# A change to a kernel

A Trainium2 kernel in Tile. Each change is traced through the code before it is run; then its result is given, and at the end why.

## The inputs

From the reference program:

~~~python
D_MODEL = 1024
BATCH = 1
SEQ = 1024
DEPTH = 1
CHUNK = 64
N_ATTN_HEADS = 8
HEAD_DIM = 64
ATTN_WIDTH = N_ATTN_HEADS * HEAD_DIM
CONV_GROUPS = 8
CONV_WIDTH_CH = 512
CONV_K = 3
Q_BLOCK = 128
FFN_HIDDEN = int(math.ceil(8 * D_MODEL / 3 / 256) * 256)
RMS_EPS = 1e-6
_COLS = [ATTN_WIDTH, ATTN_WIDTH, ATTN_WIDTH, N_ATTN_HEADS,
         CONV_WIDTH_CH, CONV_WIDTH_CH, CONV_WIDTH_CH,
         D_MODEL, D_MODEL]
IN_COLS = sum(_COLS)
_SPLITS = list(np.cumsum(_COLS)[:-1])
kernel_name = "hybrid_shortconv_fox_sandwich_block"
_drawn_inputs = setup_inputs
def setup_inputs(seed: int = 0) -> dict:
    key = jax.random.key(seed)
    ks = jax.random.split(key, 12)
    f32 = jnp.float32
    def nrm(k, shape, fan_in):
        return jax.random.normal(k, shape, f32) * (fan_in ** -0.5)
    def gain(k):
        return 1.0 + 0.05 * jax.random.normal(k, (DEPTH, D_MODEL), f32)
    return {
        "x": jax.random.normal(ks[0], (BATCH, SEQ, D_MODEL), f32),
        "norm_mix_pre": gain(ks[1]),
        "norm_mix_post": gain(ks[2]),
        "w_in": nrm(ks[3], (DEPTH, D_MODEL, IN_COLS), D_MODEL),
        "b_f": 2.0 + 0.5 * jax.random.normal(ks[4], (DEPTH, N_ATTN_HEADS), f32),
        "conv_w": nrm(ks[5], (DEPTH, CONV_K, CONV_WIDTH_CH), CONV_K),
        "w_branch": nrm(ks[6], (DEPTH, 2, ATTN_WIDTH, D_MODEL), ATTN_WIDTH),
        "w_out": nrm(ks[7], (DEPTH, D_MODEL, D_MODEL), D_MODEL),
        "norm_ffn_pre": gain(ks[8]),
        "norm_ffn_post": gain(ks[9]),
        "w_gate_up": nrm(ks[10], (DEPTH, D_MODEL, 2 * FFN_HIDDEN), D_MODEL),
        "w_down": nrm(ks[11], (DEPTH, FFN_HIDDEN, D_MODEL), FFN_HIDDEN),
    }
def setup_inputs(seed=0):
    import zlib
    import numpy as np
    out = dict(_drawn_inputs(seed))
    spreads = {}
    factors = {}
    for name, (base, spread) in spreads.items():
        noise = np.random.default_rng([zlib.crc32(name.encode()), seed]).standard_normal(out[name].shape)
        drawn = base * np.exp(spread * noise) if base else spread * noise
        out[name] = __import__('jax').numpy.asarray(drawn.astype(out[name].dtype))
    for name, factor in factors.items():
        out[name] = (out[name] * factor).astype(out[name].dtype)
    return out
~~~

## The kernel

This version passes the check below. Parts that the changes do not touch are left out, as marked.

~~~python
from collections import defaultdict, deque
from contextlib import ExitStack
from types import SimpleNamespace
import concourse.bass as bass
import concourse.tile as tile
from concourse import mybir
from concourse.masks import make_identity, make_upper_triangular
from concourse._compat import with_exitstack
F32 = mybir.dt.float32
F32R = mybir.dt.float32r
AF = mybir.ActivationFunctionType
ALU = mybir.AluOpType
PSUM = bass.MemoryType.PSUM
DRAM = bass.MemoryType.DRAM
P = 128
S = 1024
# ... lines 17 to 19 left out
NC = 512
# ... lines 21 to 35 left out
NPRE = 11
B11, B21, B22, T1, T2, T3, T4 = range(7)
A11, A12, A22, S2, S3, S4, S1 = range(7)
# ... lines 39 to 55 left out
):
    n1, n2 = slice(0, NC), slice(NC, S)
    engines = ("tensor", "vector", "scalar", "gpsimd", "sync")
    strict = [()]
    class InOrder:
        def __init__(self, name):
            self.name, self.engine = name, getattr(bass_nc, name)
        def __getattr__(self, name):
            def call(*args, **kw):
                ins = getattr(self.engine, name)(*args, **kw)
                if self.name in strict[0] and ins is not None:
# ... lines 67 to 79 left out
    def pool(name, bufs=1, side="left", space=None):
        kw = dict(name=name, bufs=bufs)
        if space is not DRAM:
            kw["reuse_waits"] = "tile"
        if space is not None:
# ... lines 85 to 92 left out
    def add(o, a, b):
        nc.vector.tensor_tensor(o, a, b, op=ALU.add)
# ... lines 95 to 102 left out
    def ahead(call, by=80):
        with tc.high_priority(offset=by):
            call()
    def copy(o, a):
        nc.scalar.activation(o, a, AF.Copy)
    def split(hi, lo, src):
        copy(hi, src)
# ... lines 110 to 116 left out
    cpool, _ = pool("const")
    stat, _ = pool("stat", 4, side="right")
    stat.tile([P, 56], F32, name="pad", bufs=1)
    dpool, _ = pool("dram", space=DRAM)
# ... lines 121 to 125 left out
    a_dram = {
        o: [dpool.tile([2, P, NC], F32, name=f"a_dram{o}{g}") for g in range(NG)]
        for o in ("A11", "A12", "A22", "S1", "S2", "S3", "S4")
    }
    pre_dram = [dpool.tile([2, P, NC], F32, name=f"pre_dram{f}") for f in range(NPRE)]
# ... lines 131 to 144 left out
    def bcast_row(row, p, by=None, **kw):
# ... lines 146 to 150 left out
    def rms_scale(ssq, rest=None, tile_=st_tile, w=1):
        return rms_finish(*rms_root(ssq, rest, tile_, w), tile_, w)
    def rms_root(ssq, rest=None, tile_=st_tile, w=1):
        va, sq = (tile_(n, w) for n in ("va", "sq"))
        eps = -0.5 * EPS if rest is None else rest[1]
        nc.vector.tensor_scalar(va, ssq, -0.5 / D, eps, op0=ALU.mult, op1=ALU.add)
        if rest is None:
            nc.scalar.activation(sq, va, AF.Sqrt, scale=-2.0)
        else:
            nc.scalar.activation(sq, ssq, AF.Sqrt, scale=1.0 / D, bias=rest[0])
# ... lines 161 to 173 left out
    def z_tile(name, dt=F32, w=S):
        return zp.tile([P, S], dt, tag="z", name=name, bufs=2)[:, :w]
# ... lines 176 to 206 left out
    for _ in range(4):
# ... lines 208 to 226 left out
    for _ in range(33):
        nc.tensor.transpose(spin[:, 0, :], ident, ident)
    def split_wv(k, halves="hl"):
        wr = wrs[k].rearrange("p (n c) -> p n c", n=2)
        if "h" in halves:
            copy(wvh[:, k], wr)
# ... lines 233 to 240 left out
    def norm_rest(st, xt, hn, rs):
        for c in (n1, n2) if st < 2 else (slice(0, D),):
# ... lines 243 to 258 left out
    def upper(st, tps):
        ss = slice(st * P, (st + 1) * P)
        ops = [tuple(t[:, :, ss] for t in b) for b in (hB11, hB21)]
        def rest():
            for q in range(2):
                copy(hraw[:, 4 * q : 4 * q + 4, ss], tps[q])
        return ops, rest
    def turn(st, hn):
# ... lines 267 to 269 left out
        if st < 4:
            ops, rest = upper(st, tps)
            for op, tp in zip(ops, tps):
                split(*op, tp)
            return ops, rest
# ... lines 275 to 280 left out
        copy(b12, tps[0])
        def rest():
            t12, t34 = (
                z_tile(n).rearrange("p (t k s) -> p t k s", t=2, k=4) for n in ("t12", "t34")
# ... lines 285 to 291 left out
        return [(b12h, b12l), bot], rest
# ... lines 293 to 307 left out
    def v_out(st, pv):
        vs = av.tile([P, VF + 8], F32, tag="vs", name="vs", bufs=2)[:, :VF]
        copy(vs.rearrange("p (n c) -> p n c", n=2), pv[:, :, :HV])
        nc.gpsimd.dma_start(v_dram[st * P : (st + 1) * P, :], vs[:, :AW])
        return lambda: add(ff[:, st, :], vs[:, AW:VF], bf)
    def v_tile(st, ops, first=None):
# ... lines 314 to 324 left out
        if first is not None:
            first()
        v_out(st, pv)()
    def high(op, tp):
        copy(op[0], tp)
    def low(op, tp):
        sub(op[1], tp, f32(op[0]))
    def norm_halves():
        xt = xq.popleft()
        hn = ap.tile([P, D], F32, tag="hn", name="hn", bufs=2)
        sa, sb, rest, neg = (st_tile(n) for n in ("ssq", "nm", "nm", "nm"))
        nc.scalar.activation(hn[:, n1], xt[:, n1], AF.Square, accum_out=sa)
        nc.vector.tensor_tensor_reduce(
            hn[:, n2], xt[:, n2], xt[:, n2], 1.0, 0.0, op0=ALU.mult, op1=ALU.add,
            accum_out=sb,
        )
        nc.vector.tensor_scalar(rest, sb, 1.0 / D, EPS, op0=ALU.mult, op1=ALU.add)
        nc.vector.tensor_scalar(neg, sb, -0.5 / D, -0.5 * EPS, op0=ALU.mult, op1=ALU.add)
        return xt, hn, rms_scale(sa, (rest, neg))
# ... lines 344 to 422 left out
    for st in range(2, ST):
        ops, rest = cur
        if st < 4:
            rest()
# ... lines 427 to 443 left out
        v_tile(st, ops, rest if st + 1 == ST else None)
        if 4 <= st < ST - 1:
            rest()
# ... lines 447 to 452 left out
    wpool, _ = pool("w")
# ... lines 454 to 457 left out
    def wtile(tag, bufs, dt=F32, shape=(P, KT, P)):
        return wpool.tile(list(shape), dt, tag=tag, name=tag, bufs=bufs)
    def raw_t():
        return wtile("raw", 3)
# ... lines 462 to 464 left out
        return wtile("lo", 3, F32R)
# ... lines 466 to 473 left out
    LO, UP = slice(0, 4), slice(4, 8)
    def prep_first(src1, there=None):
        if there is None:
# ... lines 477 to 482 left out
        return dict(A11=(h1[:, LO], l1[:, LO]), A12=(h1[:, UP], l1[:, UP])), r1
    def prep_rest(src2, r1, behind=False, keep=None):
        r2 = raw_t()
        nc.sync.dma_start(r2, kmaj(src2))
        a11, a12, a21, a22 = r1[:, LO], r1[:, UP], r2[:, LO], r2[:, UP]
        sx = wtile("sx", 1)
        s2, s3 = sx[:, LO], sx[:, UP]
        (pinned if behind else lambda call, _: call())(lambda: sub(s3, a11, a21), "vector")
        s1 = a21
        add(s1, a21, a22)
        sub(s2, s1, a11)
# ... lines 494 to 497 left out
        ops = dict(
            S2=(hx[:, LO], lx[:, LO]), S3=(hx[:, UP], lx[:, UP]),
            S1=(h2[:, LO], l2[:, LO]), A22=(h2[:, UP], l2[:, UP]),
        )
        s4 = a12 if keep == "there" else s4_t()
        sub(s4, a12, s2)
        if keep:
            return {**ops, "S4": s4, "raw": r1}
        h4, l4 = s4h_t(), s4l_t()
        split(h4, l4, s4)
        return {**ops, "S4": (h4, l4)}
# ... lines 509 to 515 left out
    def bank(psp, name):
        return psp.tile([P, NC], F32, tag="mm", name=name)
    def prod(ps, w, b, first):
        (ah, al), (bh, bl) = w, b
        kw = {} if first else dict(skip_group_check=True)
        for k in range(4):
            mm3(
                ps,
                (ah[:, k, :], al[:, k, :]),
                (bh[:, k, :], bl[:, k, :]),
                first and k == 0,
                k == 3,
                **kw,
            )
    def t_(tmp, name):
        return tmp.tile([P, NC], F32, tag=name, name=name)
    def strassen_firsts(ws, hb, psp, tmp):
        b1s = [bank(psp, "b1") for _ in ws]
        p1s = [t_(tmp, "c21") for _ in ws]
        for w, b1, p1 in zip(ws, b1s, p1s):
            prod(b1, w["A11"], hb[B11], True)
            copy(p1, b1)
        for w, b1 in zip(ws, b1s):
            prod(b1, w["A12"], hb[B21], False)
        return list(zip(b1s, p1s))
    def strassen(w, hb, psp, tmp, p1=None, mid=None):
        b1 = None
        if p1 is None:
            b1 = bank(psp, "b1")
            prod(b1, w["A11"], hb[B11], True)
            p1 = t_(tmp, "c21")
            copy(p1, b1)
        b2, b3 = bank(psp, "b2"), bank(psp, "b3")
        prod(b2, w["S2"], hb[T2], True)
        c12 = t_(tmp, "c12")
        add(c12, p1, b2)
        prod(b3, w["S1"], hb[T1], True)
        c22 = t_(tmp, "c22")
        add(c22, p1, b3)
        if b1 is not None:
            prod(b1, w["A12"], hb[B21], False)
        prod(b2, w["S3"], hb[T3], False)
        add(c22, c22, b2)
        if mid is not None:
            mid()
        prod(b3, w["S4"], hb[B22], False)
        add(c12, c12, b3)
        prod(b2, w["A22"], hb[T4], False)
        c21 = p1
        add(c21, p1, b2)
        return b1, c12, c21, c22
    class Pairs:
        def __init__(self, srcs, prep=None):
            self.srcs = deque(srcs)
            self.q = deque()
            self.prep = prep or prep_pair
        def more(self):
            if self.srcs and len(self.q) < 2:
                self.q.append(self.prep(*self.srcs.popleft()))
        def get(self, more=True):
            while more and len(self.q) < 2 and self.srcs:
                self.more()
            return self.q.popleft()
# ... lines 579 to 581 left out
    psm, psm_close = pool("psm", 6, space=PSUM)
# ... lines 583 to 590 left out
    pairs = Pairs([(wcols(a), wcols(b)) for _, _, a, b in jobs[2:]])
# ... lines 592 to 618 left out
    def forget_store(logf, pre):
        cps = bank(psm, "cps")[:, : ST * H].rearrange("p (s h) -> p s h", s=ST)
# ... lines 621 to 623 left out
        copy(cs_, cps.rearrange("p s h -> p h s"))
        return cs_
    def forget_turn(cs_):
        ctp = bank(psm, "ctp")[:, :P]
        nc.tensor.transpose(ctp[: H * ST, :], cs_.rearrange("p h s -> p (h s)"), ident)
        cT = t0_.tile([H * ST, P], F32, tag="cT", name="cT")
        copy(cT, ctp[: H * ST, :])
# ... lines 631 to 639 left out
    def k_load(j):
        kl = flat(lo_t()) if j % 2 else z_tile("kl", F32R)
        nc.sync.dma_start(f32(kl), qk_dram[j][1])
        qks[j] = [None, kl]
    def q_load(j):
        qks[j][0] = flat(raw_t()) if j else z_tile("q0")
# ... lines 646 to 648 left out
    def split_q(j, c):
        qq, (qh, ql, _, _) = qks[j][0], stacks[j]
# ... lines 651 to 654 left out
    def split_k(j, c):
        _, _, kh, kl = stacks[j]
        copy(kh[:, c], f32(kl[:, c]))
        if c.stop == S:
            return lambda: sub(kl, f32(kl), f32(kh))
    def load_v(j):
        if j:
            t = t1.tile([P, ST, P], F32, tag="v", name="v", bufs=2)
        else:
            t = z_tile("v0").rearrange("p (s c) -> p s c", c=P)
# ... lines 665 to 668 left out
    def qk(j, i):
# ... lines 670 to 672 left out
        sps = [pss.tile([P, 2, NC], F32, tag="S", name="sp", bufs=2) for _ in range(1 + wide)]
# ... lines 674 to 732 left out
    def turn_bank(t, e, half, engine, at_=None):
# ... lines 734 to 743 left out
        if at_ is None:
# ... lines 745 to 752 left out
        def drain():
            if engine == "ACT":
                copy(o, a)
# ... lines 756 to 760 left out
    NU = len(steps)
# ... lines 762 to 768 left out
    def last_pair(w):
        ma, mb = (pst.tile([P, NC], F32, tag=t, name=t) for t in ("ma", "mb"))
        def pr(ps, a, b, first):
            prod(ps, w[a], h1b[b], first)
        c21, c12, c22, c11 = (t_(pp, n) for n in ("c21", "c12", "c22", "so"))
# ... lines 774 to 777 left out
        copy(c21, ma)
        pr(mb, "A12", B21, True)
        qk_tiles(0)
        lows = split_q(0, all_), split_k(0, all_)
        add(c11, c21, mb)
# ... lines 783 to 785 left out
        pr(ma, "S2", T2, True)
        add(c12, c21, ma)
        pr(mb, "S1", T1, True)
        add(c22, c21, mb)
# ... lines 790 to 795 left out
        pr(ma, "S3", T3, False)
        add(c22, c22, ma)
        pr(mb, "S4", B22, False)
        add(c12, c12, mb)
# ... lines 800 to 806 left out
        pr(ma, "A22", T4, False)
        add(c21, c21, ma)
# ... lines 809 to 813 left out
        return c11, c12, c21, c22
# ... lines 815 to 817 left out
        for slot, (row, half) in enumerate(((k, 1), (k, 0), (4 + k, 0), (4 + k, 1))):
# ... lines 819 to 837 left out
    def wb_load(n):
        kk, c = divmod(n, 4)
        if c == 0:
            wrows[:] = [t0_.tile([P, S], F32, tag="p", name="br", bufs=2) for _ in range(2)]
# ... lines 842 to 851 left out
        first = (A12, A11, S2, S4)[c]
# ... lines 853 to 879 left out
    for ij, (kind, j, _, _) in enumerate(jobs):
        work = side.pop(ij, [])
        def mid():
            for cut, _ in work:
# ... lines 884 to 890 left out
        if ij < 2:
            if ij == 0:
# ... lines 893 to 900 left out
                for _ in range(2):
                    bank(psm, "spare")
                strict[0] = ("tensor", "scalar")
                firsts = strassen_firsts([w for w, _ in heads], h1b, psm, pp)
                strict[0] = ()
            (w, r1), (c11, p1) = heads[ij], firsts[ij]
# ... lines 907 to 909 left out
            _, c12, c21, c22 = strassen(w, h1b, psm, pp, p1, mid)
        elif ij < len(jobs) - 1:
# ... lines 912 to 914 left out
            w = pairs.get()
            if ij in (12, 13):
                cb_of(0, ij - 12)
            c11, c12, c21, c22 = strassen(w, h1b, psm, pp, None, mid)
        else:
            w = pairs.get()
# ... lines 921 to 923 left out
            c11, c12, c21, c22 = last_pair(w)
        if kind == "qk":
            so = pp.tile([P, NC], F32, tag="so", name="so")
            copy(so, c11)
            for r, c, t in ((0, n1, so), (0, n2, c12), (1, n1, c21), (1, n2, c22)):
                nc.gpsimd.dma_start(qk_dram[j][r, :, c], t)
        elif kind == "z":
            zt = z_tile("zt")
            mul(zt[:, n1], c21, c11)
            mul(zt[:, n2], c12, c22)
            zts[j] = zt
        elif kind == "gb":
            for m, parts in ((j, (c11, c12)), (j + 1, (c21, c22))):
                zt = zts.pop(m)
                for n in range(2):
# ... lines 939 to 951 left out
                    yt = ot if parts[n] is c11 else parts[n]
                    mul(yt, ot, parts[n])
                    nc.gpsimd.dma_start(ya_dram[m][:, o : o + NC], yt)
        else:
            so = c11
            strict[0] = ()
            if ij < len(jobs) - 1:
                so = pp.tile([P, NC], F32, tag="so", name="so")
                nc.scalar.activation(so, c11, AF.Sigmoid)
                for t in (c12, c21, c22):
                    nc.scalar.activation(t, t, AF.Sigmoid)
            for r, c, t in ((0, n1, so), (0, n2, c12), (1, n1, c21), (1, n2, c22)):
                nc.gpsimd.dma_start(sg_dram[j][r, :, c], t)
        for _, store in work:
# ... lines 966 to 988 left out
    def load_ya(n, m):
# ... lines 990 to 992 left out
        for x in range(2):
            nc.sync.dma_start(yr[:, x], ya_dram[m + x][:, (n1, n2)[n]])
            yas[n, m + x] = yr[:, x]
    def halve(hi, lo, src):
        copy(hi, src)
# ... lines 998 to 1001 left out
    was, sgs = {}, {}
# ... lines 1003 to 1007 left out
    def load_sg(d):
        for n, ns in enumerate((n1, n2)):
            sgs[d, n] = sg_tile()
            nc.sync.dma_start(sgs[d, n], sg_dram[d][0][:, ns])
# ... lines 1012 to 1015 left out
    def branch_a(d, n, psp, tag):
        ns = (n1, n2)[n]
        ps = psp.tile([P, NC], F32, tag=tag, name="pba")
        wh, wl = was[d]
        for k in range(4):
# ... lines 1021 to 1024 left out
            yield None if k < 3 else lambda: mul(um[:, d, ns], sgs[d, n], ps)
# ... lines 1026 to 1034 left out
    def inverse_rows(j, psp, tag, bufs=1):
# ... lines 1036 to 1051 left out
    def pv_pair(t):
        j, rows_ = steps[t]
        k0 = 0
        for i in rows_:
# ... lines 1056 to 1067 left out
            if i % 4 == 0:
                copy(
# ... lines 1070 to 1072 left out
    def divide(j, n):
        ns = (n1, n2)[n]
        mul(yb[:, j, ns], yb[:, j, ns], rbs[j][:, ns])
# ... lines 1076 to 1086 left out
    def load_wbr(o):
        if o == A12:
            h, l = (wtile("raw", 3, F32R) for _ in range(2))
        else:
            h = hi_t()
            l = kblk(z_tile("wbl", F32R)) if o in (S1, A22) else lo_t()
# ... lines 1093 to 1096 left out
    yb11, yb12 = yb[:, low_k, n2], yb[:, low_k, n1]
    yb21, yb22 = yb[:, up_k, n2], yb[:, up_k, n1]
    def cut_b11():
        tb[B11] = tuple(khalf(wtile("raw", 3, F32R)) for _ in range(2))
# ... lines 1101 to 1103 left out
    def cut_t1():
        tb[T1] = khalf(wtile("raw", 3, F32R)), khalf(wtile("sx", 1, F32R))
        return halve(*tb[T1], yb11)
# ... lines 1107 to 1111 left out
    cuts, at = defaultdict(list), defaultdict(list)
    for j, k1_, k2_, q1_, q2_ in ((1, 2, 3, 4, 5), (2, 10, 10, 10, 11), (3, 14, 15, 16, 17)):
        cuts[k1_] += [do(qk_tiles, j), do(split_k, j, n1)]
        cuts[k2_].append(do(split_k, j, n2))
        cuts[q1_].append(do(split_q, j, n1 if j == 3 else n2))
        cuts[q2_].append(do(split_q, j, n2 if j == 3 else n1))
# ... lines 1118 to 1136 left out
    for o, t in ((A11, 19), (S1, 20), (S2, 24), (S4, 25)):
# ... lines 1138 to 1144 left out
    for t in range(2, NU + 2):
        turned = None
        now = groups(t) if t < NU else ([], [])
# ... lines 1148 to 1159 left out
        def fills():
            lows.extend(f for f in (g() for g in cuts.pop(t, ())) if f)
            muls.extend(m for m in (next(fill, None) for _ in range(units.get(t, 0))) if m)
        if t == NU:
            lasts = []
            for e, engines in enumerate((("ACT", "DVE"), ("DVE", "ACT"))):
                two = pss.tile([P, 2, NC], F32, tag="S", name="tps2", bufs=2)
                lasts += [turn_bank(back, e, half, eng, two) for half, eng in enumerate(engines)]
# ... lines 1168 to 1181 left out
        for i, e in now[0]:
# ... lines 1183 to 1189 left out
        for i, e in now[0]:
# ... lines 1191 to 1195 left out
        for i, e in now[1]:
# ... lines 1197 to 1201 left out
        if t == NU - 1:
            for i, e in now[1]:
# ... lines 1204 to 1208 left out
        if t < NU - 1:
            for i, e in now[1]:
# ... lines 1211 to 1215 left out
    assert not at and not cuts and next(fill, None) is None, (at, cuts)
    pss_close()
    pst_close()
    psm, psm_close = pool("psm2", 8, space=PSUM)
# ... lines 1220 to 1232 left out
    PAIRS = ST // 2
    firsts, s3 = [None] * PAIRS, [None] * PAIRS
# ... lines 1235 to 1237 left out
    def first_ops(i, th, tl):
        a = slice(2 * i * P, (2 * i + 1) * P)
        if i % 2:
            split(th, tl, um[:, :, a])
            firsts[i] = dict(A11=(th[:, LO], tl[:, LO]), A12=(th[:, UP], tl[:, UP]))
        else:
# ... lines 1244 to 1246 left out
            for o, src, h, l in zip(("A11", "A12"), blocks(i), th, tl):
                split(h, l, src)
                firsts[i][o] = h, l
    def kept_halves(t):
        return t[:, n1], t[:, n2]
# ... lines 1252 to 1254 left out
    def sums(i, t):
        a11, a12, a21, a22 = blocks(i)
        s3[i] = t
        minus(i, t, a11, a21)
        minus(i, a21, a21, a22, ALU.add)
        minus(i, a11, a21, a11)
        minus(i, a12, a12, a11)
    wo[B11], wo[B21] = x_tile(0), x_tile(1)
    temps = wx.tile([P, 8, NC], F32, tag="x2", name="temps", bufs=1)
    p_s = [
        x for _ in range(2) for x in kept_halves(t0_.tile([P, S], F32, tag="cb", name="p_s", bufs=2))
    ]
    v_s, u_s = ([temps[:, 4 * i + u, :] for u in range(4)] for i in range(2))
    def gate(d, ns, sg=None):
        sg = sg_tile() if sg is None else sg
        nc.sync.dma_start(sg, sg_dram[d][1, :, ns])
# ... lines 1271 to 1280 left out
    def merge(d, ns, t, c, sg):
# ... lines 1282 to 1284 left out
        add(um[:, d, ns], um[:, d, ns], t)
    for _ in range(5):
        bank(psm, "spare")
    for m in branch_a(KT - 1, 0, psm, "mm"):
        pass
    for n in range(2):
        nc.scalar.activation(sgs[KT - 1, n], sgs[KT - 1, n], AF.Sigmoid)
    m()
    for m in branch_a(KT - 2, 1, psm, "mm"):
        pass
    m()
    for m in branch_a(KT - 1, 1, psm, "mm"):
        pass
    yh0, yl0 = halves_of(0)
    tb[B22], tb[T2] = ((yh0[:, k], yl0[:, k]) for k in (low_k, up_k))
    divide(3, 0)
    split(*tb[B22], yb22)
    m()
    pbanks = [psm.tile([P, NC], F32, tag="mm", name="pbp") for _ in range(4)]
    for u in range(4):
        prod_b(pbanks[u], A11, u, B11, True)
        copy(p_s[u], pbanks[u])
# ... lines 1307 to 1309 left out
        if u == 1:
            split(*tb[T2], yb22)
    early = [gate(2 * u + x, n1) for u in range(2) for x in range(2)]
    load_wbr(S3)
    load_wbr(A12)
# ... lines 1315 to 1317 left out
    tb[T3], tb[T4] = ((yh1[:, k], yl1[:, k]) for k in (low_k, up_k))
    split(*tb[T3], yb12)
    tb[B21] = tuple(
        t0_.tile([P, S], F32R, tag="p", name="b21", bufs=2).rearrange("p (k c) -> p k c", k=2)
        for _ in range(2)
    )
    split(*tb[B21], yb21)
    sub(yb21, yb21, yb22)
    split(*tb[T4], yb21)
    vbanks = [psm.tile([P, NC], F32, tag="mm", name="pbv") for _ in range(4)]
    for u in range(4):
        prod_b(vbanks[u], S1, u, T1, True)
        copy(v_s[u], vbanks[u])
    load_wbr(A22)
    late = [
        x for t in (wtile("raw", 3), wtile("sx", 1)) for x in kept_halves(flat(t))
    ]
    late = {u: [gate(2 * u + 1 - x, n2, late.pop(0)) for x in range(2)] for u in (3, 0)}
    strict[0] = ("tensor", "sync", "vector", "scalar")
    for u in range(4):
        sg2, sg1 = early[2 * u : 2 * u + 2]
        prod_b(pbanks[u], S2, u, T2, False)
        copy(u_s[u], pbanks[u])
        prod_b(vbanks[u], S4, u, B22, False)
        add(u_s[u], u_s[u], vbanks[u])
        copy(vbanks[u], p_s[u])
        merge(2 * u, n1, u_s[u], u_s[u], sg2)
        prod_b(pbanks[u], S3, u, T3, False)
# ... lines 1346 to 1351 left out
    late |= {u: [gate(2 * u + 1 - x, n2) for x in range(2)] for u in (1, 2)}
    for u in range(4):
        load_wo(B21, u)
    for u in range(4):
        prod_b(pbanks[u], A22, u, T4, False)
        copy(v_s[u], pbanks[u])
        prod_b(vbanks[u], A12, u, B21, False)
        copy(u_s[u], vbanks[u])
        for x, t in enumerate((v_s[u], u_s[u])):
            sg = late[u][x]
            merge(2 * u + 1 - x, n2, sg, t, sg)
# ... lines 1363 to 1367 left out
    for n, o in ((3, T1), (2, T2)):
# ... lines 1369 to 1376 left out
    psm, psm_close = pool("psm3", 4, space=PSUM)
# ... lines 1378 to 1380 left out
    for n, o in ((4, T3), (5, T4)):
# ... lines 1382 to 1384 left out
    for o in (T3, T4):
# ... lines 1386 to 1388 left out
    def st2(name, bufs=2):
# ... lines 1390 to 1399 left out
    for i in range(1, PAIRS):
        sums(i, ep.tile([P, 4, P], F32, name="s3") if i == 3 else sx[:, 4 * i - 4 : 4 * i])
    strict[0] = ()
    def load_xt(st):
        xt = ep.tile([P, D], F32, name="xt") if st % 3 == 2 else z_tile("xt")
# ... lines 1405 to 1408 left out
    qas, qbs = ([st2(n, PAIRS) for _ in range(PAIRS)] for n in ("qa", "qb"))
    wob = [t and both(t) for t in wo]
    b1s, b3s, c22s = {}, {}, {}
    def first(i):
        b1s[i] = pk.tile([P, NC], F32, tag="p1", name="p1")
        prod(b1s[i], firsts[i]["A11"], wob[B11], True)
        t = raw_t() if i < 3 else ep.tile([P, KT, P], F32, name="keep")
        keeps.append(flat(t))
        copy(keeps[i][:, n2], b1s[i])
    def second(i):
        q = bank(psm, "q")
        prod(q, firsts[i]["A12"], wob[B21], True)
        add(keeps[i][:, n1], keeps[i][:, n2], q)
        square(keeps[i][:, n1], qas[i][:, 0:1])
    def rest_ops(i):
# ... lines 1424 to 1429 left out
        split(hx[:, UP], lx[:, UP], s3[i])
        h4, l4 = s4h_t(), s4l_t()
        split(h4, l4, um[:, UP, a])
        return dict(
            S2=(hx[:, LO], lx[:, LO]), S3=(hx[:, UP], lx[:, UP]),
            S1=(h1[:, LO], l1[:, LO]), A22=(h1[:, UP], l1[:, UP]),
            S4=(h4, l4),
        )
    def p_s2(i):
        prod(b1s[i], rests[i]["S2"], wob[T2], False)
        copy(keeps[i][:, n2], b1s[i])
    def p_s1(i):
        b3s[i] = bank(psm, "b3")
        prod(b3s[i], rests[i]["S1"], wob[T1], True)
    def p_s3(i):
        prod(b1s[i], rests[i]["S3"], wob[T3], False)
        c22s[i] = t_(fe, "c22")
        def keep():
            copy(c22s[i], b1s[i])
# ... lines 1449 to 1451 left out
    def p_s4(i):
        prod(b3s[i], rests[i]["S4"], wob[B22], False)
        add(keeps[i][:, n2], keeps[i][:, n2], b3s[i])
        square(keeps[i][:, n2], qbs[i][:, 0:1])
    def p_a22(i):
        prod(b1s[i], rests[i]["A22"], wob[T4], False)
        square(b1s[i], qas[i][:, 1:2])
    def e_norm(i):
# ... lines 1460 to 1463 left out
        xp = [xts.popleft() for _ in range(2)]
        ssq = st2("ssq")
        for e, parts in enumerate(
            (((slice(0, D), keeps[i]),), ((n1, b1s[i]), (n2, c22s[i])))
        ):
            for ns, c in parts:
                nc.vector.scalar_tensor_tensor(
                    tt[e][:, ns], c, rs[:, e : e + 1], gpo[:, ns], op0=ALU.mult, op1=ALU.mult
# ... lines 1472 to 1484 left out
    def e_turn(i, tiles=(0, 1), halves=(0, 1)):
        for e in tiles:
            st = 2 * i + e
            ss = slice(st * P, (st + 1) * P)
            for q in halves:
                tp = psm.tile([P, 4, P], F32, tag="mm", name="tp")
# ... lines 1491 to 1497 left out
                ahead(lambda: copy(um[:, 4 * q : 4 * q + 4, ss], tp))
    for step in (first, second):
        step(0)
        step(1)
    for step in (first, second):
        step(2)
        step(3)
    wo[B22] = x_tile(0)
    wob[B22] = both(wo[B22])
    for k in range(4):
        load_wo(B22, k)
    def f_src(f):
        return wgu[:, f * P : (f + 1) * P], wgu[:, FH + f * P : FH + (f + 1) * P]
    FIRSTS = [*range(2, NPRE), 0, 1]
    begun, kept = {}, {}
    def f_begin(n, b1, p1):
        f = FIRSTS[n]
        w, _ = prep_first(f_src(f)[0])
        prod(b1, w["A11"], hb[B11], True)
        pinned(lambda: copy(p1, b1), *(("scalar",) if n >= 8 else ()))
        if f > 1:
            nc.gpsimd.dma_start(pre_dram[f][0], p1)
        begun[n] = w, b1, p1
    def f_end(n, c11):
        f = FIRSTS[n]
        w, b1, p1 = begun.pop(n)
        prod(b1, w["A12"], hb[B21], False)
        copy(c11, b1)
        if f > 1:
            nc.gpsimd.dma_start(pre_dram[f][1], c11)
        else:
            kept[f] = p1, c11
    h2b11 = x_tile(1)
    hb = [both(h2b11)]
    def half_split(b, i):
        ss = slice(2 * i * P, (2 * i + 2) * P)
        split(hb[b][0][:, :, ss], hb[b][1][:, :, ss], um[:, (LO, UP)[b], ss])
    def h2_sums(sl):
# ... lines 1536 to 1539 left out
        u, w = wtile("sx", 1), kblk(z_tile("w"))
# ... lines 1541 to 1544 left out
        for o, t in ((T2, u[:, UP]), (T1, u[:, LO]), (T3, w[:, LO]), (T4, w[:, UP])):
            split(hb[o][0][:, :, a], hb[o][1][:, :, a], t)
# ... lines 1547 to 1550 left out
    for i in range(PAIRS):
# ... lines 1552 to 1559 left out
            p_s2(i + 1)
        if i > 1:
            e_turn(i - 2, (1,), (0,))
        if i == 3:
            p_a22(i)
        if i > 1:
            e_turn(i - 2, (1,), (1,))
            half_split(B11, i - 2)
        if i == 2:
            hb.append(both(x_tile(2)))
        if i > 1:
            half_split(B21, i - 2)
        for p_ in ((p_a22, p_s4), (p_s4, p_a22), (p_s4, p_a22), (p_s4,))[i]:
            p_(i)
        e_norm(i)
    hb.append(None)
    hb += [both(x_tile(n, p)) for n, p in ((0, wx), (3, wx), (4, wy), (5, wy))]
    sx = flat(wtile("sx", 1))
    early = [sx[:, n1], sx[:, n2], t_(fe, "c22"), t_(fe, "c22")]
    def begin_early(f):
        if f == 2:
            raw_t()
        f_begin(f, pk.tile([P, NC], F32, tag="p1", name="b1"), early[f])
    def end_early(f):
        f_end(f, flat(s4_t()))
    strict[0] = ()
    begin_early(0)
    e_turn(2)
    begin_early(1)
    end_early(0)
    begin_early(2)
    end_early(1)
    begin_early(3)
    e_turn(3)
    end_early(2)
    end_early(3)
    ep_close()
    fe_close()
    psm_close()
    pk_close()
    psm, psm_close = pool("psm4", 8, space=PSUM)
    hc_pool, hc_close = pool("hc")
    fp, fp_close = pool("f", 2)
    hch = hc_pool.tile([P, 4, NC], F32R, name="hch")
    hcl = hc_pool.tile([P, 4, NC], F32R, name="hcl")
    hb[B22] = hch, hcl
    def first_tile(n, name, slot):
        f = FIRSTS[n]
        return um[:, slot, (n1, n2)[f]] if f < 2 else t_(fp, name)
    for n in range(4, NPRE + 1):
        if n < NPRE:
            f_begin(n, bank(psm, "b1"), first_tile(n, "c21", 7))
        if n > 4:
            f_end(n - 1, first_tile(n - 1, "c12", 6))
        if n < 8:
            h2_sums(n - 4)
        if n == 8:
            for sl in range(4):
                a = slice(sl * P, (sl + 1) * P)
                b = slice(NC + sl * P, NC + (sl + 1) * P)
                pinned(lambda: split(hch[:, :, a], hcl[:, :, a], um[:, UP, b]), "scalar")
    wd = wdn.rearrange("(k h p) d -> h p k d", h=2, p=P)
    def pairs_of(t):
        return flat(t).rearrange("p (a b) -> p a b", a=2)
    def y_base(k):
        return 4 * (k % 2) if k < 4 else 0
    def y_slot(f):
        return um[:, y_base(f // 2) + f % 2, :]
    def y_sums(k):
        y1, y2 = y_slot(2 * k), y_slot(2 * k + 1)
        u = um[:, y_base(k) + 2 : y_base(k) + 4, :].rearrange(
            "p a (b c) -> p (a b) c", b=2
        )
        ops = dict(A11=y1[:, n1], A12=y2[:, n1], A22=y2[:, n2])
        ops |= {f"S{n + 1}": u[:, n] for n in range(4)}
        add(ops["S1"], y1[:, n2], ops["A22"])
        sub(ops["S3"], ops["A11"], y1[:, n2])
        sub(ops["S2"], ops["S1"], ops["A11"])
        sub(ops["S4"], ops["A12"], ops["S2"])
        for o, t in ops.items():
# ... lines 1640 to 1646 stand in the diff
        slots = dict(c21=4, c12=5, c22=6)
        def __init__(self):
            self.count = dict.fromkeys(self.slots, 0)
        def tile(self, shape, dt, tag, name):
            self.count[tag] += 1
            return um[:, self.slots[tag], (n1, n2)[self.count[tag] % 2]]
    first2, last2 = slice(0, 2), slice(2, 4)
    left, right = slice(0, NC // 2), slice(NC // 2, NC)
    def quarters(t):
        return {B11: t[:, first2, left], B21: t[:, last2, left], B22: t[:, last2, right]}
    def b_level():
        hh, ll = quarters(hch), quarters(hcl)
        b12 = hch[:, first2, right], hcl[:, first2, right]
        room = [um[:, s_, n].rearrange("p (a b) -> p a b", a=2) for s_ in (7, 2) for n in (n1, n2)]
        r1, r2, r3, r4 = room
        h = {o: f32(t) for o, t in hh.items()}
        l = {o: f32(t) for o, t in ll.items()}
        h12, l12 = (f32(t) for t in b12)
        t2h, t2l, t3h, t3l, t4h, t4l = (
            t2.tile([P, 2, NC // 2], F32R, name=f"t2{n}{x}") for n in range(3) for x in "hl"
        )
        sub(r1, h12, h[B11])
        sub(r3, l12, l[B11])
        add(r1, r1, r3)
        sub(r2, h[B22], r1)
        add(r2, r2, l[B22])
        split(t2h, t2l, r2)
        sub(r3, h[B22], h12)
        sub(r4, l[B22], l12)
        add(r3, r3, r4)
        split(t3h, t3l, r3)
        sub(r4, h[B21], r2)
        add(r4, r4, l[B21])
        split(t4h, t4l, r4)
        split(*b12, r1)
        ops = {o: (hh[o], ll[o]) for o in (B11, B21, B22)}
        return {**ops, T1: b12, T2: (t2h, t2l), T3: (t3h, t3l), T4: (t4h, t4l)}
    def a_level(s4, raw):
        a11, a12, a21, a22 = s4[:, first2], s4[:, last2], raw[:, 4:6], raw[:, 6:8]
        s3_ = raw[:, first2]
        h0, l0 = s4h_t(), s4l_t()
        split(h0, l0, s4)
        sub(s3_, a11, a21)
        add(a21, a21, a22)
        sub(a11, a21, a11)
        sub(a12, a12, a11)
        h1, l1 = s4h_t(), s4l_t()
        split(h1, l1, raw[:, UP])
        za, zb = (kblk(z_tile(n, F32R)) for n in ("l2a", "l2b"))
        split(za[:, LO], za[:, UP], s4)
        split(zb[:, first2], zb[:, last2], s3_)
        return dict(
            A11=(h0[:, first2], l0[:, first2]), A12=(h0[:, last2], l0[:, last2]),
            S1=(h1[:, first2], l1[:, first2]), A22=(h1[:, last2], l1[:, last2]),
            S2=(za[:, 0:2], za[:, 4:6]), S4=(za[:, 2:4], za[:, 6:8]),
            S3=(zb[:, first2], zb[:, last2]),
        )
    def prod2(ps, o, b, first=False):
        (ah, al), (bh, bl) = o, b
        for k in range(2):
            mm3(
                ps, (ah[:, k, :], al[:, k, :]), (bh[:, k, :], bl[:, k, :]),
                first and k == 0, k == 1, skip_group_check=True,
            )
    def prep_even(f):
        a, b = f_src(f)
        w, r1 = prep_first(a)
        return {**w, **prep_rest(b, r1, keep="own")}
    def prep_odd(f, even):
        a, b = f_src(f)
        w, r1 = prep_first(a)
        w |= prep_rest(b, r1, keep="there")
        return w, a_level(even["S4"], r1)
    class Block:
# ... lines 1721 to 1754 stand in the diff
        prod2(zb_[:, left], w2["A11"], hb2[B11])
        copy(tq[:, left], zb_[:, left])
        prod2(x.b3[:, left], w2["A12"], hb2[B21])
        prod2(x.b3[:, right], w2["S4"], hb2[B22])
        add(x.c12, x.c12, x.b3)
        prod2(y.b3[:, left], w2["A22"], hb2[T4])
        add(y.c12, y.c12, y.b3)
        prod2(zb_[:, left], w2["S2"], hb2[T2])
        copy(tq[:, right], zb_[:, left])
        y.a22()
        prod2(zb_[:, left], w2["S3"], hb2[T3])
        def ends():
            add(x.c12, x.c12, tq)
            for b in (x, y):
                add(b.c12[:, right], b.c12[:, right], zb_[:, right])
            for n in (left, right):
                add(y.c12[:, n], y.c12[:, n], zb_[:, left])
            x.end()
            y.end()
        return ends
    def down_first():
        ra, rb = pairs_of(raw_t()), pairs_of(raw_t())
        nc.sync.dma_start(ra, a_dram["A11"][0].rearrange("k p c -> p k c"))
        nc.sync.dma_start(rb, wd[0][:, 0:2, n1])
        ops = [(pairs_of(hi_t()), pairs_of(lo_t())) for _ in range(2)]
        split(*ops[0], ra)
        split(*ops[1], rb)
        return ops
# ... lines 1783 to 1802 stand in the diff
    t2, t2_close = pool("t2")
    later = Later()
    even = prep_even(NPRE + 1)
    g1, g2, u1_, u2 = strassen(lone, hb, psm, later)
    gated(NPRE, n1, g1, u1_)
    gated(NPRE, n2, g2, u2)
    ahead_of = {}
    for f in range(NPRE + 1, NF, 2):
        odd, w2 = prep_odd(f + 1, even)
        if f == NPRE + 1:
            hb2 = b_level()
            y_sums(NPRE // 2)
        x, y = Block(f, even), Block(f + 1, odd)
        def more():
            if f + 2 < NF:
                ahead_of["even"] = prep_even(f + 2)
            else:
                ahead_of["down"] = down_first()
        strict[0] = ("tensor",)
        ends = two_blocks(x, y, w2, more)
        strict[0] = ()
        even = ahead_of.get("even")
        if f + 2 < NF:
            ends()
            y_sums(f // 2)
    down0 = ahead_of["down"]
    t2_close()
    hc_close()
    wy_close()
    wx_close()
    yb_close()
    gp, gp_close = pool("g")
    gfo = gp.tile([P, D], F32, name="gfo")
    tl = [gp.tile([P, 2, NC], F32, name=f"tl{g}") for g in range(NG)]
    gp.tile([P, D], F32, tag="x2", name="room", bufs=4)
    gp.tile([P, 2, NC], F32, tag="graw", name="room", bufs=4)
    tk = [gp.tile([P, 2, NC], F32, name=f"tk{g}") for g in range(NG)]
    count = {"raw": 0, "ops": 1}
    SETS = TAIL
    def cut(t, g):
        return t[:, : min(2, NK - 2 * g)]
    def g_tile(tag, bufs, dt=F32):
        return gp.tile([P, 2, NC], dt, tag=tag, name=tag, bufs=bufs)
    def d_raw():
        count["raw"] += 1
        n = count["raw"]
        return pairs_of(raw_t()) if n < 3 or n % 2 else g_tile("graw", 4)
    def d_ops():
        n = count["ops"] % SETS
        count["ops"] += 1
        hi = [
            pairs_of(hi_t()) if 2 * n + x < 4 else g_tile("ghi", 2 * SETS - 4, F32R)
            for x in range(2)
        ]
        lo = [
            pairs_of(lo_t()) if 2 * n + x < 3 else g_tile("glo", 2 * SETS - 3, F32R)
            for x in range(2)
        ]
        return (hi[0], lo[0]), (hi[1], lo[1])
    def load_w(h, cols, g, t=None):
        t = cut(d_raw() if t is None else t, g)
        nc.sync.dma_start(t, wd[h][:, 2 * g : min(2 * g + 2, NK), cols])
        return t
    def moving(o, g):
        k, l = cut(tk[g], g), cut(tl[g], g)
        if o == "B11":
            load_w(0, n1, g, k)
            return k, None
        if o == "B21":
            w = load_w(1, n1, g)
            def then():
                if g == 0:
                    load_w(0, n1, g, k)
                sub(k, load_w(0, n2, g), k)
            return w, then
        if o == "T1":
            def then():
                load_w(1, n2, g, l)
                sub(k, l, k)
            return k, then
        if o == "B22":
# ... lines 1884 to 1887 left out
        if o == "T2":
            return k, lambda: sub(k, load_w(1, n1, g), k)
        return l if o == "T3" else k, None
    def prep_down(a, b, g):
# ... lines 1892 to 1900 left out
        if then is not None:
            then()
        return ha, hb_
    prods = [
        ("A11", "B11"), ("A12", "B21"), ("S1", "T1"), ("S4", "B22"),
        ("S2", "T2"), ("S3", "T3"), ("A22", "T4"),
# ... lines 1907 to 1913 left out
    def banks():
        return [bank(psm, "pd") for _ in range(4)]
# ... lines 1916 to 1943 left out
    p1, c22, c11, c12 = (quarter(s_) for s_ in (4, 6, 0, 2))
    def wide(name, w=4):
        return gp.tile([P, w], F32, name=name)
    sums = {n: wide(f"sum_{n}") for n in ("c11", "c12", "c22", "c21", "both", "rest", "neg")}
    wide("pad", 72)
    def sq_scale(o, c, key, sl):
        junk = gp.tile([P, NC], F32, tag="junk", name="junk", bufs=2)
        nc.scalar.activation(junk, c, AF.Square, accum_out=sums[key][:, sl : sl + 1])
        mul(o, c, gfo[:, n1 if key in ("c11", "c21") else n2])
# ... lines 1953 to 1956 left out
    def finish(tile_, xt, rs, parts):
        for ns, c in parts:
            nc.vector.scalar_tensor_tensor(c, c, rs, xt[:, ns], op0=ALU.mult, op1=ALU.add)
            nc.sync.dma_start(o2d[tile_ * P : (tile_ + 1) * P, ns], c)
    rs0, xts0 = [], []
    def rows_0(sl):
        if sl == 0:
            for t in range(4):
                xts0.append(load_x2(t))
                sq_scale(c12[t], c12[t], "c12", t)
            add(sums["both"], sums["c11"], sums["c12"])
            rs0.append(rms_scale(sums["both"], None, wide, 4))
        finish(sl, xts0[sl], rs0[0][:, sl : sl + 1], ((n1, c11[sl]), (n2, c12[sl])))
    xts1 = []
    def rows_1(sl):
        xts1.append(load_x2(4 + sl))
        sq_scale(c22[sl], c22[sl], "c22", sl)
        if sl == 3:
            for n, f in (("rest", 1.0), ("neg", -0.5)):
                nc.vector.tensor_scalar(
                    sums[n], sums["c22"], f / D, f * EPS, op0=ALU.mult, op1=ALU.add
                )
    def last(sl):
        sq_scale(p1[sl], xb[sl], "c21", sl)
        one = slice(sl, sl + 1)
        rs = rms_scale(sums["c21"][:, one], [sums[n][:, one] for n in ("rest", "neg")])
        finish(4 + sl, xts1[sl], rs, ((n2, c22[sl]), (n1, p1[sl])))
# ... lines 1984 to 1986 left out
    ready.extend(prep_down(*jobs_d.popleft()) for _ in range(2))
# ... lines 1988 to 1991 left out
    product(xb, True, to(p1, copy, xb))
    nc.sync.dma_start(gfo, norm_ffn_post[0].partition_broadcast(P))
    yb_ = banks()
    product(yb_, True, to(c11, add, p1, yb_))
    zb = banks()
    product(zb, True, to(c22, copy, zb))
    product(
        zb, False, to(c12, copy, zb),
        between=lambda sl: sq_scale(c11[sl], c11[sl], "c11", sl),
    )
    product(xb, False, to(c12, add, c12, xb))
    product(xb, False, to(c22, add, c22, xb), between=rows_0)
# ... lines 2004 to 2038 left out
~~~

## The check

Each version is built for the chip and then run in the instruction-level simulator with its race detector on. The run must end, and the outputs must be finite and agree with the reference within bounds. A version can fail by a data race, a semaphore race, a deadlock, NaN or inf, wrong values, a read of memory that it has not written, or a refusal by the build. The simulator fills memory that was never written with NaN and refuses most reads of bytes that still belong to an earlier tile. Tile gives a tile its slot at its first write; tiles of one tag take their slots in the order in which the code first writes them, while other ready work may be reordered; a deadlock over slots is found when the kernel is built.

## Change 1, to the kernel above

~~~diff
--- before.py
+++ after.py
@@ -1640,7 +1640,7 @@
             nc.gpsimd.dma_start(a_dram[o][k // 2][k % 2], t)
     def gated(f, ns, g, u, t=None):
         y = y_slot(f)[:, ns]
-        t = y if t is None else t[:, ns]
+        t = y if t is None else t
         nc.scalar.activation(t, g, AF.Silu)
         mul(y, t, u)
     class Later:
@@ -1721,34 +1721,36 @@
         def __init__(self, f, w):
             self.f, self.w = f, w
         def a11(self):
-            self.b1, self.p1 = bank(psm, "b1"), t_(later, "c21")
+            self.b1, self.c11 = bank(psm, "b1"), t_(later, "c21")
             prod(self.b1, self.w["A11"], hb[B11], True)
-            copy(self.p1, self.b1)
+            copy(self.c11, self.b1)
+        def s1(self):
+            self.b3 = bank(psm, "b3")
+            prod(self.b3, self.w["S1"], hb[T1], True)
         def s2(self):
-            self.b2, self.c12 = bank(psm, "b2"), t_(later, "c12")
-            prod(self.b2, self.w["S2"], hb[T2], True)
-            add(self.c12, self.p1, self.b2)
-        def s1(self):
-            self.b3, self.c22 = bank(psm, "b3"), t_(later, "c22")
-            prod(self.b3, self.w["S1"], hb[T1], True)
-            add(self.c22, self.p1, self.b3)
+            self.c12 = t_(later, "c12")
+            prod(self.b1, self.w["S2"], hb[T2], False)
+            copy(self.c12, self.b1)
         def a12(self):
-            prod(self.b1, self.w["A12"], hb[B21], False)
+            b2 = bank(psm, "b2")
+            prod(b2, self.w["A12"], hb[B21], True)
+            add(self.c11, self.c11, b2)
         def s3(self):
-            prod(self.b2, self.w["S3"], hb[T3], False)
-            add(self.c22, self.c22, self.b2)
+            self.c22 = t_(later, "c22")
+            prod(self.b1, self.w["S3"], hb[T3], False)
+            copy(self.c22, self.b1)
+            add(self.c22, self.c22, self.b3)
         def a22(self):
-            prod(self.b2, self.w["A22"], hb[T4], False)
-            add(self.p1, self.p1, self.b2)
-            gated(self.f, n1, self.b1, self.p1)
+            prod(self.b1, self.w["A22"], hb[T4], False)
+            gated(self.f, n1, self.c11, self.b1)
         def end(self):
             gated(self.f, n2, self.c12, self.c22)
     def two_blocks(x, y, w2, more):
         tq = um[:, 7, n1]
-        for step in (x.a11, x.s2, x.s1, x.a12, x.s3):
+        for step in (x.a11, x.s1, x.s2, x.a12, x.s3):
             step()
         more()
-        for step in (y.a11, x.a22, y.s2, y.s1, y.a12, y.s3):
+        for step in (y.a11, x.a22, y.s1, y.s2, y.a12, y.s3):
             step()
         zb_ = bank(psm, "zb")
         prod2(zb_[:, right], w2["S1"], hb2[T1], True)
@@ -1783,20 +1785,42 @@
     rest = Pairs([f_src(f) for f in range(NPRE)], prep_rest_alone)
     for _ in range(2):
         rest.more()
+    class Rest:
+        def __init__(self, f):
+            self.f, self.w = f, rest.get(False)
+            if f in kept:
+                self.p1, self.g1 = kept[f]
+            else:
+                self.p1 = t_(fp, "c21")
+                nc.gpsimd.dma_start(self.p1, pre_dram[f][0])
+                self.g1 = z_tile("c11", w=NC)
+                nc.gpsimd.dma_start(self.g1, pre_dram[f][1])
+            self.b2, self.c12 = bank(psm, "b2"), t_(fp, "c12")
+            prod(self.b2, self.w["S2"], hb[T2], True)
+            add(self.c12, self.p1, self.b2)
+            copy(self.b2, self.c12)
+        def two(self):
+            self.b3, self.c22 = bank(psm, "b3"), t_(fp, "c22")
+            prod(self.b3, self.w["S1"], hb[T1], True)
+            prod(self.b2, self.w["S3"], hb[T3], False)
+            copy(self.c22, self.b2)
+            add(self.c22, self.c22, self.b3)
+        def end(self):
+            prod(self.b2, self.w["A22"], hb[T4], False)
+            prod(self.b3, self.w["S4"], hb[B22], False)
+            gated(self.f, n1, self.g1, self.b2, self.g1)
+            add(self.c12, self.c12, self.b3)
+            gated(self.f, n2, self.c12, self.c22, self.c12)
+    now = Rest(0)
     for f in range(NPRE):
-        if f in kept:
-            p1, g1 = kept[f]
+        now.two()
+        rest.more()
+        if f + 1 < NPRE:
+            after = Rest(f + 1)
         else:
-            p1 = t_(fp, "c21")
-            nc.gpsimd.dma_start(p1, pre_dram[f][0])
-            g1 = z_tile("c11", w=NC)
-            nc.gpsimd.dma_start(g1, pre_dram[f][1])
-        _, g2, u1_, u2 = strassen(rest.get(False), hb, psm, fp, p1, rest.more)
-        if f == NPRE - 1:
             lone = prep_pair(*f_src(NPRE))
-        sgs = z_tile("sgf")
-        gated(f, n1, g1, u1_, sgs)
-        gated(f, n2, g2, u2, sgs)
+        now.end()
+        now = after
         if f % 2:
             y_sums(f // 2)
     fp_close()
~~~

### Trace

1. Hunks in order.
 - `gated`: `t` is now taken as given instead of sliced with `[:, ns]`.
 - `Block`: `p1` becomes `c11`. P1 stays in bank `b1`, and S2, S3 and A22 accumulate there. `A12` gets its own short-lived bank `b2`. `c22` is first written in `s3`.
 - `two_blocks`: `s1` now precedes `s2`.
 - The `f in range(NPRE)` loop: `strassen` is replaced by `Rest`, which has banks `b2` and `b3`, tiles c21/c12/c22 of `fp` and one z tile. `Rest(f + 1)` is built before `now.end()`. An ACT write `copy(self.b2, self.c12)` seeds PSUM. `sgs` is gone, and `lone` is prepared before the last `end()`.

2. `gated` shapes. The old caller passed the S-wide `sgs`. The new ones pass `self.g1` and `self.c12`, both NC wide, against `y_slot(f)[:, ns]`, also 512 wide. The other printed calls (lone, Block) pass no `t`, so they use `y`. Silu runs in place on g1 or c12, followed by `mul(y, t, u)`. The shapes agree.

3. `Block` algebra, compared with `strassen`, where c11 = P1+A12B21, c12 = P1+S2T2+S1T1+S4B22, c22 = P1+S1T1+S2T2+S3T3 and c21 = P1+S2T2+S3T3+A22T4.
 - After `a11`, b1 = P1 and c11 = P1.
 - `s1`: b3 = S1T1.
 - `s2`: b1 = P1+S2T2, copied to c12.
 - `a12`: c11 += A12B21.
 - `s3`: b1 += S3T3, and c22 = b1 + b3, read before `two_blocks` adds A12/S4 terms into b3 for the second-level S4·B22.
 - `a22`: b1 = c21.

 `gated(self.f, n1, self.c11, self.b1)` is silu(c11)·c21, as before. `add(x.c12, x.c12, x.b3)` then supplies S1T1 plus part of the S4 term, and `ends` adds the rest. All four match.

4. Are the written bits right in `b1`? `prod(self.b1, A11, ..., True)` starts the bank over 512 columns and 128 partitions. Later prods pass `first=False` and add where the bits are set. They also carry `skip_group_check=True`. The reads in between (`copy(self.c12, self.b1)`, `copy(self.c22, self.b1)`) conflict with the following matmul on the same tile, and Tile orders them. The new `b2` opens its own bank with `True`, so its bit clearing cannot reach b1 or b3.

5. Operand rules. `mul(y, t, u)` now takes `u` from PSUM with `t` in SBUF, which is one PSUM input. The body of `mul` is left out, but `mul(um[:, d, ns], sgs[d, n], ps)` in `branch_a` already takes that form. `add(self.c11, self.c11, b2)` also has only one PSUM input.

6. Banks of `psm4` (8). One trip of `two_blocks` takes x.b1, x.b3, x.b2, y.b1, y.b3, y.b2 and zb_: seven, of which both b2 are freed by one add. No other attribute (`p1`, `b2`) is read by the printed rest of `two_blocks`. In the `Rest` loop, b2 and b3 of f plus b2 of f+1 make three.

7. `Later` counters. The lone strassen takes count 1 of each tag (n2). x at f=12 takes 2 (n1), y takes 3 (n2). There is still one call per tag per block, so the halves alternate as before. The later first write of c22 comes after the previous `ends()` has read that half.

8. `Rest` algebra.
 - b2 = S2T2, and c12 = p1 + b2.
 - ACT writes c12 back to b2.
 - S3 accumulates, so b2 = P1+S2T2+S3T3. c22 = b2 + b3 with b3 = S1T1.
 - `end`: b2 += A22T4 gives c21, b3 += S4B22, and c12 += b3.

 All match, and g1 is the stored c11.

9. Suspicion: does a matmul accumulate onto the ACT-written seed? The Trainium skill's PSUM page says ScalarE writes neither set nor clear the bits, and that a matmul without `first_mm` adds to engine data where the bit is set. Its warning is that a nonzero seed is lost where the bit is clear. Here `prod(self.b2, S2, ..., True)` has just written every column of that bank in all quadrants, so all the bits are set. No other start hits that bank while the tile lives. The write is fp32, so the 4-byte rule holds. The kernel also has `copy(vbanks[u], p_s[u])` followed by `prod_b(vbanks[u], A12, u, B21, False)`. DVE add, ACT copy and PE S3 touch one tile, so Tile's dependencies chain them.

10. Weight slots, trip 0. Two `more()` calls prepare w0 and w1. `Rest(0)` takes w0. `two()` uses S1 and S3, then `more()` prepares w2 while w0 still owes A22 and S4. The old `mid` stood at the same point, with the same two products owing. New on PE in between is S2 of w1, whose preparation precedes w2's. Could PE wait on work queued behind w2's preparation? `end()`'s A22 needs the c22 copy from b2, and S4 needs the c22 add from b3. Both come before `more()`. There is no cycle. A middle trip (f=5) is identical: w5 owes, w6 is taken, w7 is being prepared.

11. Last trip, f=10. `more()` is empty, and `lone` is prepared before `end()`. Its tiles may wait for w10's A22 and S4 operands, but those PE products depend only on earlier ACT/DVE work. The `prep_pair` body is left out; any blocked preparation there is released by PE without needing it. `now = after` keeps the old object harmlessly.

12. Activation slots.
 - z has 2 bufs. c11(f) and c11(f+1) are live together, and c11(f+2) is asked for after `end(f)`. The former pair c11 plus sgs also held two.
 - `fp` has 2 bufs: c12(f) and c12(f+1) overlap, two again. p1 dies at its add, and c22 is written after the previous `end`.

13. Kept rows. For f=0 and 1, p1 lies in um slot 7 and g1 in slot 6. Trips 0 and 1 write y slots 0 and 1, and `y_sums(0)` writes slots 2 and 3. Slots 6 and 7 are rewritten by `y_sums(1)` in trip 3, after `end(1)`. The in-place Silu on slot 6 has no later reader. The pre_dram reads go through Tile's DRAM tiles, so their writes come first.

14. Forecast. No fault is found. The riskiest new access is the ACT seed in `b2`, closed by `prod(self.b2, self.w["S2"], hb[T2], True)`, which sets the bits. What remains is slot order in unprinted helpers. The version is expected to pass.

Verdict before the run: it passes the check (chance of passing: 88 in 100).

### Result

The version passed the check. It also gave the right result on a Trainium2 chip.

## Why change 1 passed

A near version deadlocked:

~~~text
DeadlockException: Deadlock detected!
Tile sgf_7690 (needed by I-7691, InstActivation from kernel.py::65) is waiting for a slot of tag 'z' of pool 'z' (bufs=2); all of that tag's slots are held by c11_7537, c11_7648.
Tile c21_7957 (needed by I-7958, InstDMACopy from kernel.py::65) is waiting for a slot of tag 'c21' (without tag= or offset=, a tile's tag is its name) of pool 'f' (bufs=2); all of that tag's slots are held by c21_7746, c21_7857.
Tile c12_7751 (needed by I-7764, InstTensorTensor from kernel.py::65) is waiting for a slot of tag 'c12' (without tag= or offset=, a tile's tag is its name) of pool 'f' (bufs=2); all of that tag's slots are held by c12_7540, c12_7651.
[cut]
~~~

From that version to this one:

~~~diff
--- before.py
+++ after.py
@@ -1641,5 +1641,5 @@
     def gated(f, ns, g, u, t=None):
         y = y_slot(f)[:, ns]
-        t = y if t is None else t[:, ns]
+        t = y if t is None else t
         nc.scalar.activation(t, g, AF.Silu)
         mul(y, t, u)
@@ -1809,8 +1809,7 @@
             prod(self.b2, self.w["A22"], hb[T4], False)
             prod(self.b3, self.w["S4"], hb[B22], False)
-            sgs = z_tile("sgf")
-            gated(self.f, n1, self.g1, self.b2, sgs)
+            gated(self.f, n1, self.g1, self.b2, self.g1)
             add(self.c12, self.c12, self.b3)
-            gated(self.f, n2, self.c12, self.c22, sgs)
+            gated(self.f, n2, self.c12, self.c22, self.c12)
     now = Rest(0)
     for f in range(NPRE):
~~~

The weak place is the overlap: `after = Rest(f + 1)` runs before `now.end()`, so each `Rest` holds its z tile across the next one's first write. `z_tile` gives tag z `bufs=2`. From f = 2, when `kept` no longer supplies `g1`, c11(f) and c11(f+1) fill both slots.

The near version then asked for a third, `sgs = z_tile("sgf")`. Its first writer is the Silu that is also the first reader of `self.g1`. That Silu waits for a slot, and c11(f) is released only after it, while c11(f+1) waits for an `end()` still later. The message says so: sgf_7690 waits on tag z, held by c11_7537 and c11_7648. The c12 wait follows: c12_7540 is released only after its own Silu into `sgs`. The c21 wait is likely downstream of the same stop.

This version writes Silu in place, `gated(self.f, n1, self.g1, self.b2, self.g1)` and likewise for c12, so no third z tile exists. `t = y if t is None else t` lets those 512-wide tiles pass unsliced. The earlier kernel also used sgf, but took c11(f+1) only after `gated` of f.

The deciding rule is slot counting: the code's `bufs=2` and the message.

The trace in hindsight. The forecast was right. Step 12 decided it: two c11 tiles live together in two z slots, two c12 tiles in two slots of `fp`, and the next c11 asked for only after `end(f)`. It counted correctly but did not say that one more z tile would close a cycle. The pass settles the doubts over PSUM seeding in step 9 for this kernel; the right chip result agrees. Steps 5, 10 and 11 leaned partly on left-out bodies (`mul`, `prep_pair`, `prep_rest_alone`), and the build shows no slot cycle there.

To carry over. When a software-pipelined loop starts the next trip's object before ending the current one, count per tag the tiles both trips hold at that moment, and check that any scratch tile first written in the ending part still has a slot.
